# Row-wise infinity norm: automatic synchronisation replaced by one critical section with hand-placed semaphores across loads, reductions, transposes and stores

A Trainium2 kernel in Tile, reviewed for correctness before it was run.

## The reference

~~~python
import numpy as np
def setup_inputs():
    return {
        "x": np.random.randn(8192, 8192).astype(np.float32),
    }
def reference(x: np.ndarray) -> np.ndarray:
    return np.linalg.norm(x, ord=np.inf, axis=1)
import numpy as _np_drawn
_drawn = setup_inputs
def setup_inputs():
    _np_drawn.random.seed(28297910)
    return _drawn()
~~~

## The kernel before

This version passed the check below.

~~~python
from contextlib import ExitStack
import concourse.bass as bass
import concourse.tile as tile
from concourse import mybir
from concourse.masks import make_identity
from concourse._compat import with_exitstack
P = 128
FP32 = mybir.dt.float32
MAX = mybir.AluOpType.max
HEAD = 4
PAIRS = 28
PIECES = (
    [[8192]] * HEAD
    + [[16384]] * 23
    + [[8192, 8192], [7232, 9152], [6720, 9664], [8640, 7744], [5568, 5568, 5248]]
    + [[4480, 3712], [3392, 1920, 2880], [2752, 1600, 2048, 1792]]
    + [[1792, 1664, 1472, 1280, 1088, 896]]
)
RING = 3 * 16384
CUT = 48
K = 4
@with_exitstack
def kernel_body(
    ctx: ExitStack,
    tc: tile.TileContext,
    x: bass.AP,
    out: bass.AP,
):
    nc = tc.nc
    n_rows, n_cols = x.shape
    R = n_rows // P
    assert R == 64 and n_cols == 8192
    X_ONE = 2 * PAIRS
    single = ctx.enter_context(tc.tile_pool(name="single", bufs=1))
    psum_pool = ctx.enter_context(tc.tile_pool(name="psum", bufs=1, space=bass.MemoryType.PSUM))
    ring = single.tile([P, RING], FP32)
    res = single.tile([P, R - 1], FP32)
    part = single.tile([P, R - 1 - CUT, K], FP32)
    nc.gpsimd.memset(part, 0.0)
    ident = single.tile([P, P], FP32)
    make_identity(nc, ident)
    n_last = len(PIECES[-1]) - 1
    w_last = PIECES[-1][-1]
    last = single.tile([P, w_last + n_last], FP32)
    fin = single.tile([P, 1], FP32)
    def absmax(dst, src):
        nc.vector.tensor_reduce(
            out=dst, in_=src, axis=mybir.AxisListType.X, op=MAX, apply_absolute_value=True,
        )
    def singles_out():
        n = R - 1 - X_ONE
        ps = psum_pool.tile([n, P], FP32, name="ps_singles")
        sb = single.tile([n, P], FP32, name="sb_singles")
        nc.tensor.transpose(ps, res[:, X_ONE:], ident)
        nc.scalar.copy(sb, ps)
        nc.scalar.dma_start(
            out=out[X_ONE * P : (R - 1) * P].rearrange("(r p) -> r p", p=P), in_=sb
        )
    def pairs_out():
        sb = single.tile([PAIRS, P, 2], FP32, name="sb_pairs")
        both = res[:, :X_ONE].rearrange("p (g r) -> p g r", r=2)
        for r in range(2):
            ps = psum_pool.tile([PAIRS, P], FP32, name=f"ps_pairs{r}")
            nc.tensor.transpose(ps, both[:, :, r], ident)
            nc.scalar.copy(sb[:, :, r], ps)
        nc.scalar.dma_start(
            out=out[: X_ONE * P].rearrange("(g p r) -> g p r", p=P, r=2), in_=sb
        )
    at = 0
    next_pair, next_one = 0, X_ONE
    for u, widths in enumerate(PIECES):
        k = sum(widths) // n_cols
        if k == 2:
            row, next_pair = next_pair, next_pair + 2
        else:
            row, next_one = next_one, next_one + 1
        src = x[row * P : (row + k) * P].rearrange("(p r) m -> p (r m)", r=k)
        off = 0
        n_part = {}
        for h, w in enumerate(widths):
            final = u == len(PIECES) - 1 and h == n_last
            if final:
                buf = last[:, :w]
            else:
                if at + w > RING:
                    at = 0
                buf = ring[:, at : at + w]
                at += w
            nc.sync.dma_start(out=buf, in_=src[:, off : off + w])
            if final:
                absmax(fin[:, :1], last)
                break
            s = 0
            while s < w:
                r = row + (off + s) // n_cols
                left = n_cols - (off + s) % n_cols
                c = (w - s) // n_cols if left == n_cols else 0
                if c and r + c <= CUT:
                    absmax(
                        res[:, r : r + c],
                        buf[:, s : s + c * n_cols].rearrange("p (c m) -> p c m", m=n_cols),
                    )
                    s += c * n_cols
                    continue
                e = min(w, s + left)
                i = n_part.get(r, 0)
                n_part[r] = i + 1
                if r == R - 1:
                    absmax(last[:, w_last + i : w_last + i + 1], buf[:, s:e])
                else:
                    absmax(part[:, r - CUT, i : i + 1], buf[:, s:e])
                s = e
            off += w
        if u == len(PIECES) - 2:
            nc.vector.tensor_reduce(
                out=res[:, CUT:], in_=part, axis=mybir.AxisListType.X, op=MAX,
            )
            pairs_out()
            singles_out()
    fin_ps = psum_pool.tile([1, P], FP32)
    fin_sb = single.tile([1, P], FP32)
    nc.tensor.transpose(fin_ps, fin, ident)
    nc.vector.tensor_copy(out=fin_sb, in_=fin_ps)
    nc.sync.dma_start(out=out[(R - 1) * P :].rearrange("(r p) -> r p", p=P), in_=fin_sb)
_INS = ['x']
_OUTS = [((8192,), 'float32')]
def kernel(**inputs):
    import numpy as _np
    import concourse.bacc as _bacc
    import concourse.tile as _tile
    from concourse import mybir as _mybir
    from concourse.bass_utils import run_bass_kernel_spmd as _run
    nc = _bacc.Bacc("TRN2", target_bir_lowering=False, num_devices=1)
    arrays, args = {}, []
    for name in _INS:
        a = _np.ascontiguousarray(inputs[name])
        if a.dtype.kind in "iu":
            a = a.astype(_np.int64)
        arrays[f"in_{name}_dram"] = a
        args.append(nc.dram_tensor(f"in_{name}_dram", a.shape, _mybir.dt.from_np(a.dtype), kind="ExternalInput").ap())
    for i, (shape, dtype) in enumerate(_OUTS):
        dt = _mybir.dt.from_np(_np.dtype(dtype))
        args.append(nc.dram_tensor(f"out_{i}_dram", shape, dt, kind="ExternalOutput").ap())
    with _tile.TileContext(nc) as tc:
        kernel_body(tc, *args)
    r = _run(nc, [arrays], core_ids=[0])
    got = tuple(r.results[0][f"out_{i}_dram"] for i in range(len(_OUTS)))
    return got[0]
~~~

## The change

The kernel streams x through a three-slot SBUF ring, takes row-wise absolute maxima on the Vector engine, transposes the results on the Tensor engine and stores them. This version moves all of that into one critical section and orders it with its own semaphores instead of generated ones. Loads signal 24 rotating lanes, one running counter of reductions recycles the ring, and small counters chain memsets, transposes, copies and stores. The aim is to issue only the waits the dataflow needs.

~~~diff
--- before.py
+++ after.py
@@ -1,9 +1,8 @@
 from contextlib import ExitStack
 import concourse.bass as bass
 import concourse.tile as tile
 from concourse import mybir
-from concourse.masks import make_identity
 from concourse._compat import with_exitstack
 P = 128
 FP32 = mybir.dt.float32
 MAX = mybir.AluOpType.max
@@ -18,8 +17,9 @@
 )
 RING = 3 * 16384
 CUT = 48
 K = 4
+LANES = 24
 @with_exitstack
 def kernel_body(
     ctx: ExitStack,
     tc: tile.TileContext,
@@ -30,99 +30,136 @@
     n_rows, n_cols = x.shape
     R = n_rows // P
     assert R == 64 and n_cols == 8192
     X_ONE = 2 * PAIRS
+    n_ones = R - 1 - X_ONE
     single = ctx.enter_context(tc.tile_pool(name="single", bufs=1))
     psum_pool = ctx.enter_context(tc.tile_pool(name="psum", bufs=1, space=bass.MemoryType.PSUM))
     ring = single.tile([P, RING], FP32)
     res = single.tile([P, R - 1], FP32)
     part = single.tile([P, R - 1 - CUT, K], FP32)
-    nc.gpsimd.memset(part, 0.0)
     ident = single.tile([P, P], FP32)
-    make_identity(nc, ident)
     n_last = len(PIECES[-1]) - 1
     w_last = PIECES[-1][-1]
     last = single.tile([P, w_last + n_last], FP32)
     fin = single.tile([P, 1], FP32)
-    def absmax(dst, src):
-        nc.vector.tensor_reduce(
-            out=dst, in_=src, axis=mybir.AxisListType.X, op=MAX, apply_absolute_value=True,
-        )
-    def singles_out():
-        n = R - 1 - X_ONE
-        ps = psum_pool.tile([n, P], FP32, name="ps_singles")
-        sb = single.tile([n, P], FP32, name="sb_singles")
-        nc.tensor.transpose(ps, res[:, X_ONE:], ident)
-        nc.scalar.copy(sb, ps)
-        nc.scalar.dma_start(
-            out=out[X_ONE * P : (R - 1) * P].rearrange("(r p) -> r p", p=P), in_=sb
-        )
-    def pairs_out():
-        sb = single.tile([PAIRS, P, 2], FP32, name="sb_pairs")
-        both = res[:, :X_ONE].rearrange("p (g r) -> p g r", r=2)
-        for r in range(2):
-            ps = psum_pool.tile([PAIRS, P], FP32, name=f"ps_pairs{r}")
-            nc.tensor.transpose(ps, both[:, :, r], ident)
-            nc.scalar.copy(sb[:, :, r], ps)
-        nc.scalar.dma_start(
-            out=out[: X_ONE * P].rearrange("(g p r) -> g p r", p=P, r=2), in_=sb
-        )
+    fin_sb = single.tile([1, P], FP32)
+    sb_ones = single.tile([n_ones, P], FP32)
+    sb_pairs = single.tile([PAIRS, P, 2], FP32)
+    ps_ones = psum_pool.tile([n_ones, P], FP32)
+    ps_pairs = [psum_pool.tile([PAIRS, P], FP32, name=f"ps_pairs{r}") for r in range(2)]
+    fin_ps = psum_pool.tile([1, P], FP32)
+    landed = [tc.alloc_semaphore(f"landed{i}") for i in range(LANES)]
+    reduced = tc.alloc_semaphore("reduced")
+    ready = tc.alloc_semaphore("ready")
+    turned = tc.alloc_semaphore("turned")
+    copied = tc.alloc_semaphore("copied")
+    stored = tc.alloc_semaphore("stored")
+    loads = []
     at = 0
     next_pair, next_one = 0, X_ONE
-    for u, widths in enumerate(PIECES):
+    for widths in PIECES:
         k = sum(widths) // n_cols
         if k == 2:
             row, next_pair = next_pair, next_pair + 2
         else:
             row, next_one = next_one, next_one + 1
-        src = x[row * P : (row + k) * P].rearrange("(p r) m -> p (r m)", r=k)
         off = 0
+        for w in widths:
+            if at + w > RING:
+                at = 0
+            loads.append((row, off, w, k, at))
+            at += w
+            off += w
+    n_loads = len(loads)
+    joined_before = n_loads - len(PIECES[-1])
+    with tc.tile_critical():
+        nc.gpsimd.memset(part, 0.0).then_inc(ready)
+        nc.gpsimd.memset(ident, 0.0).then_inc(ready)
+        nc.gpsimd.affine_select(
+            out=ident, in_=ident, compare_op=mybir.AluOpType.not_equal, fill=1.0, base=0,
+            pattern=[[-1, P]], channel_multiplier=1,
+        )._wait_ge(ready, 2).then_inc(ready)
+        count = 0
+        done_at = []
+        def dve(ins):
+            nonlocal count
+            count += 1
+            return ins.then_inc(reduced)
+        def absmax(dst, src):
+            return dve(nc.vector.tensor_reduce(
+                out=dst, in_=src, axis=mybir.AxisListType.X, op=MAX, apply_absolute_value=True,
+            ))
         n_part = {}
-        for h, w in enumerate(widths):
-            final = u == len(PIECES) - 1 and h == n_last
+        nc.vector.wait_ge(ready, 1)
+        for i, (row, off, w, k, at) in enumerate(loads):
+            final = i == n_loads - 1
+            buf = last[:, :w] if final else ring[:, at : at + w]
+            src = x[row * P : (row + k) * P].rearrange("(p r) m -> p (r m)", r=k)
+            load = nc.sync.dma_start(out=buf, in_=src[:, off : off + w])
+            load.then_inc(landed[i % LANES], 16)
+            if not final:
+                over = [
+                    j for j in range(i)
+                    if loads[j][4] < at + w and at < loads[j][4] + loads[j][2]
+                ]
+                if over:
+                    load._wait_ge(reduced, done_at[over[-1]])
+            def first(ins):
+                ins._wait_ge(landed[i % LANES], 16 * (i // LANES + 1))
+            if i == joined_before:
+                nc.vector.wait_ge(reduced, count)
+                dve(nc.vector.tensor_reduce(
+                    out=res[:, CUT:], in_=part, axis=mybir.AxisListType.X, op=MAX,
+                ))
+                joined = count
             if final:
-                buf = last[:, :w]
-            else:
-                if at + w > RING:
-                    at = 0
-                buf = ring[:, at : at + w]
-                at += w
-            nc.sync.dma_start(out=buf, in_=src[:, off : off + w])
-            if final:
-                absmax(fin[:, :1], last)
+                nc.vector.wait_ge(reduced, count)
+                first(absmax(fin[:, :1], last))
                 break
             s = 0
             while s < w:
                 r = row + (off + s) // n_cols
                 left = n_cols - (off + s) % n_cols
                 c = (w - s) // n_cols if left == n_cols else 0
                 if c and r + c <= CUT:
-                    absmax(
+                    e = s + c * n_cols
+                    red = absmax(
                         res[:, r : r + c],
-                        buf[:, s : s + c * n_cols].rearrange("p (c m) -> p c m", m=n_cols),
+                        buf[:, s:e].rearrange("p (c m) -> p c m", m=n_cols),
                     )
-                    s += c * n_cols
-                    continue
-                e = min(w, s + left)
-                i = n_part.get(r, 0)
-                n_part[r] = i + 1
-                if r == R - 1:
-                    absmax(last[:, w_last + i : w_last + i + 1], buf[:, s:e])
                 else:
-                    absmax(part[:, r - CUT, i : i + 1], buf[:, s:e])
+                    e = min(w, s + left)
+                    h = n_part.get(r, 0)
+                    n_part[r] = h + 1
+                    if r == R - 1:
+                        red = absmax(last[:, w_last + h : w_last + h + 1], buf[:, s:e])
+                    else:
+                        red = absmax(part[:, r - CUT, h : h + 1], buf[:, s:e])
+                if s == 0:
+                    first(red)
                 s = e
-            off += w
-        if u == len(PIECES) - 2:
-            nc.vector.tensor_reduce(
-                out=res[:, CUT:], in_=part, axis=mybir.AxisListType.X, op=MAX,
-            )
-            pairs_out()
-            singles_out()
-    fin_ps = psum_pool.tile([1, P], FP32)
-    fin_sb = single.tile([1, P], FP32)
-    nc.tensor.transpose(fin_ps, fin, ident)
-    nc.vector.tensor_copy(out=fin_sb, in_=fin_ps)
-    nc.sync.dma_start(out=out[(R - 1) * P :].rearrange("(r p) -> r p", p=P), in_=fin_sb)
+            done_at.append(count)
+        nc.tensor.wait_ge(ready, 3)
+        nc.tensor.wait_ge(reduced, joined)
+        both = res[:, :X_ONE].rearrange("p (g r) -> p g r", r=2)
+        for r in range(2):
+            nc.tensor.transpose(ps_pairs[r], both[:, :, r], ident).then_inc(turned)
+            nc.scalar.copy(sb_pairs[:, :, r], ps_pairs[r])._wait_ge(turned, r + 1).then_inc(copied)
+        nc.tensor.transpose(ps_ones, res[:, X_ONE:], ident).then_inc(turned)
+        nc.scalar.copy(sb_ones, ps_ones)._wait_ge(turned, 3).then_inc(copied)
+        nc.scalar.dma_start(
+            out=out[: X_ONE * P].rearrange("(g p r) -> g p r", p=P, r=2), in_=sb_pairs
+        )._wait_ge(copied, 2).then_inc(stored, 16)
+        nc.scalar.dma_start(
+            out=out[X_ONE * P : (R - 1) * P].rearrange("(r p) -> r p", p=P), in_=sb_ones
+        )._wait_ge(copied, 3).then_inc(stored, 16)
+        nc.tensor.transpose(fin_ps, fin, ident)._wait_ge(reduced, count).then_inc(turned)
+        nc.vector.tensor_copy(out=fin_sb, in_=fin_ps)._wait_ge(turned, 4).then_inc(copied)
+        nc.sync.dma_start(
+            out=out[(R - 1) * P :].rearrange("(r p) -> r p", p=P), in_=fin_sb
+        )._wait_ge(copied, 4).then_inc(stored, 16)
+    nc.gpsimd.wait_ge(stored, 48)
 _INS = ['x']
 _OUTS = [((8192,), 'float32')]
 def kernel(**inputs):
     import numpy as _np
~~~

## The check

The check is the build for the chip, then a run in the instruction-level simulator with its race detector on. The run must end, and the outputs must be finite and agree with the reference within bounds. The ways it can end:

A. it passes
B. a data race: two accesses to the same memory (SBUF, PSUM or DRAM) that nothing orders, a PSUM bank conflict among them
C. a semaphore race: a wait that different increments can meet, or an increment or clear that is not ordered with a wait and can change what the wait sees
D. deadlock or hang: instructions wait on each other for ever, whether the build finds the cycle, the simulator stops, or the run times out
E. NaN or inf turns up in an output or on the way
F. wrong values: finite, but they differ from the reference by more than the check allows
G. a read of memory that was never written or still holds another tile's data, or an access out of bounds
H. the build refuses the kernel: no space, an operand or instruction that the hardware rules do not allow, or a check of the builder such as low-precision accumulation
I. the chip stops the program with an error

## The review, before the run

**Load lanes.** `PIECES` gives 53 loads, and `landed[i % LANES]` is shared by loads i, i+24 and i+48. Sharing is safe only if load i has landed and been waited for before load i+24 is issued.
- Load 24 waits on the reduction of load 21, and load 29 on that of load 25.
- Loads 47 to 51 lie in columns 24576 to 31872 and wait on load 34. That is later than loads 23 to 27, the previous users of their lanes.
- Load 52 has no wait of its own but follows load 51 on the same queue, and 34 ≥ 28.
- The values `16 * (i // LANES + 1)` match. Safe.

**Ring reuse.** `over[-1]` is the latest overlapping load, `done_at` grows monotonically, and only the Vector engine increments `reduced`. Waiting for the last overlap therefore covers the earlier ones. Load 33 (16384..25024) overlaps loads 27 and 28 and waits on 28. Load 47 (24576..26368) overlaps 33 and 34 and waits on 34. Safe.

**Reductions.** `first(red)` puts the landing wait on the first reduction of a load, and the later ones follow in queue order. The closure uses `i`, and the inner counter is now `h`, so `i` is not overwritten. `part` is zeroed before `nc.vector.wait_ge(ready, 1)` passes, because both memsets run in order on one engine. The join at load 47 follows `nc.vector.wait_ge(reduced, count)`, and rows 48 to 62 are complete by load 46. The final reduction has the same guard for the five partials in `last`, plus its own landing wait. The Trainium skill's VectorE page says same-engine read-after-write needs such a wait, and it is present here.

**Identity and transposes.** `affine_select` waits for `ready` 2 and raises it to 3, and the Tensor engine waits for 3 and for `joined`. The last transpose waits for the full `count`. Only the Tensor engine increments `turned`, so waits of 1, 2, 3 and 4 each name one transpose. The four PSUM tiles have separate banks.

**Space, shapes, initialisation.** The ring takes 192 KiB per partition and the rest about 7 KiB, as before. `res`, `part`, `last` and `ident` are fully written before they are read. No row in `part` needs more than K = 4 partials. The arithmetic is unchanged.

**`copied`: the place that deserves the least trust.** Four instructions increment it. Three are Scalar copies: two into `sb_pairs` and one into `sb_ones`. The fourth is on another engine: `nc.vector.tensor_copy(out=fin_sb, in_=fin_ps)._wait_ge(turned, 4).then_inc(copied)`.

The waits are 2 for the pairs store, 3 for the singles store and 4 for the final store. The last needs every increment and is sound. The first two assume that the Vector increment comes fourth.

No line orders it so. The Vector copy waits for the fourth transpose, which waits for `reduced` and follows the other transposes in its own queue. No edge leads from any Scalar copy, or from the Scalar queue's waits on `copied`, to the Tensor or Vector engine.

A permitted order is: Scalar copy 0 completes (1), the Vector copy completes (2), and the pairs store passes `_wait_ge(copied, 2)` while `sb_pairs[:, :, 1]` is still being written. In the same way, two Scalar copies plus the Vector copy satisfy 3 before `sb_ones` is done. The store being on the Scalar queue does not help, since the semaphore is what stands for completion of the copy.

In normal timing the last row's loads separate the two by microseconds, so values would probably be right. A race detector that asks which increments can satisfy a wait should still object. A separate semaphore for `fin_sb` would remove the ambiguity.

**Stores and ending.** `stored` collects three increments of 16 and is only waited on for 48, so it needs all of them. `nc.gpsimd.wait_ge(stored, 48)` stands outside the critical section. Ahead of the GpSimd memsets it would deadlock, but it is traced after the section, so program order should hold. No cycle appears among the other waits.

Chances: A 0.13, B 0.06, C 0.70, D 0.05, E 0.01, F 0.01, G 0.01, H 0.03, I 0.00.

Forecast: C.

## The result

The version deadlocked.

~~~text
DeadlockException: Deadlock detected!
  line 181, in kernel: with _tile.TileContext(nc) as tc:
~~~

## The repair

A later version passed the same check. Against the failing version:

~~~diff
--- before.py
+++ after.py
@@ -53,6 +53,7 @@
     ready = tc.alloc_semaphore("ready")
     turned = tc.alloc_semaphore("turned")
     copied = tc.alloc_semaphore("copied")
+    whole = tc.alloc_semaphore("whole")
     stored = tc.alloc_semaphore("stored")
     loads = []
     at = 0
@@ -154,11 +155,11 @@
             out=out[X_ONE * P : (R - 1) * P].rearrange("(r p) -> r p", p=P), in_=sb_ones
         )._wait_ge(copied, 3).then_inc(stored, 16)
         nc.tensor.transpose(fin_ps, fin, ident)._wait_ge(reduced, count).then_inc(turned)
-        nc.vector.tensor_copy(out=fin_sb, in_=fin_ps)._wait_ge(turned, 4).then_inc(copied)
+        nc.vector.tensor_copy(out=fin_sb, in_=fin_ps)._wait_ge(turned, 4).then_inc(whole)
         nc.sync.dma_start(
             out=out[(R - 1) * P :].rearrange("(r p) -> r p", p=P), in_=fin_sb
-        )._wait_ge(copied, 4).then_inc(stored, 16)
-    nc.gpsimd.wait_ge(stored, 48)
+        )._wait_ge(whole, 1).then_inc(stored, 16)
+        nc.gpsimd.wait_ge(stored, 48)
 _INS = ['x']
 _OUTS = [((8192,), 'float32')]
 def kernel(**inputs):
~~~

## Which parts matter

Each of these was run through the same check:

- only the part of the repair at lines 56 to 56 (from `stored = tc.alloc_semaphore("stored")`) of the failing version: deadlocked, as before

## Why

The likeliest cause is the last line of the kernel body, `nc.gpsimd.wait_ge(stored, 48)`, which stands outside `with tc.tile_critical():`.

**Where the failure is raised.** The message points at `with _tile.TileContext(nc) as tc:`, not at the `kernel_body(tc, *args)` call below it. Tracing had finished, and the exception came on leaving the context, where scheduling is done. The simulator and its race detector were never reached.

**Code order.** The instructions the wait depends on come first, all inside the critical section. They begin with `nc.gpsimd.memset(part, 0.0).then_inc(ready)` and end with the last of the three stores that raise `stored` by 16 each. The wait comes last, outside the section.

If that order held on GpSimd, 3 × 16 = 48 would arrive and the wait would pass. So either the order did not hold, or the build could not credit the section's increments to that wait.

**What should have kept the order.** The wait names no tile, so the data dependencies that order other instructions give it no edge to the section. Ready work may be reordered. Only the section's own instructions are kept together as a unit.

**The cycle, if the wait goes first on GpSimd:**
- GpSimd stops at `stored` ≥ 48, so the memsets do not run and `ready` stays 0.
- Vector stops at `nc.vector.wait_ge(ready, 1)`, so `reduced` stays 0.
- Loads 0 to 4 fill the ring (4 × 8192 + 16384 = 49152). Load 5 wraps to column 0, overlaps loads 0 and 1, and waits for `reduced` ≥ 2.
- Tensor stops at `nc.tensor.wait_ge(ready, 3)`, so `turned` and `copied` stay 0. No store is issued and `stored` stays 0.

**What the repair does.** It moves the wait inside the section, behind the memsets and `affine_select` in GpSimd's order. With that order the cycle cannot form. If the order was the fault, this cures it and does not merely silence the check.

**The `whole` semaphore.** The other part of the repair gives the Vector copy its own semaphore, and by arithmetic it is not about the deadlock. In the failing version `copied` gets four increments against waits of 2, 3 and 4. In the repaired one it gets three against 2 and 3, and `whole` gets one against 1. Every wait is reachable in both, and an increment that arrives early can only release a wait.

The change does remove a real ambiguity: the Vector increment could meet a wait meant for a Scalar copy. Whether the detector would have reported that is not run.

Every other wait in the section is unchanged in the version that passed, so none of them is unsatisfiable on its own. Pools and tiles are unchanged too, which speaks against a deadlock over slots.

**What is not settled.** The one partial run added only `whole = tc.alloc_semaphore("whole")`, which nothing then used. It still deadlocked, as expected, and separates nothing else. Moving the wait alone, and using `whole` with the wait left outside, are not run. The message names neither instruction nor semaphore, so whether the scheduler put the wait first, or failed to match it with increments inside the section, is not shown.

## On a chip

The build raised the error, so no program reached a chip. If the wait were emitted ahead of the memsets, the code's own wait chain could never be met, and the Trainium skill's "Debugging Trainium Hangs" page lists an unsatisfiable set of semaphore waits as a cause of a hang. That the emitted order would have been this one is not shown.

## The review in hindsight

The review found the line that the evidence points to and stated the likeliest failure: "Ahead of the GpSimd memsets it would deadlock". It closed the point with "but it is traced after the section, so program order should hold", and gave D only 0.05. The step that went wrong was taking trace order as execution order without asking what would enforce it.

The code answers that before any run. `nc.gpsimd.wait_ge(stored, 48)` reads and writes no tile. Its indentation puts it outside the one block that is kept together, and the author's semaphores are the only link to the stores. The review demanded an ordering edge for every increment of `copied`, but asked none for this wait.

The forecast, C, rested on `copied`. That ambiguity follows from the code, and the repair removes it, but it belongs to a check that comes after the build. The build failed first, so whether it would have been reported is not run.

The findings on lanes, ring reuse, reductions and transposes agree with the repaired version, which passed with those lines unchanged.

## What to carry to other kernels

When hand-placed semaphores move into a critical section, check every wait on them, the closing one included: it should stand inside the section too, or something other than its place in the code must order it behind the increments. A bare wait outside names no tile, so do not count on its place in the code to keep it behind the increments it needs. For each such wait, suppose it is placed first on its engine and follow the chain: if the increments need that same engine, it is a cycle. Weigh build-time failures before those that only a later run can report.
